# A change to a kernel

A Trainium2 kernel in raw Bass. Each change is traced through the code before it is run; then its result is given, and at the end why.

## The inputs

From the reference program:

~~~python
D_MODEL = 2048
BATCH = 1
SEQ = 256
DEPTH = 2
DEC_BATCH = 8
DEC_SEQ = 4
PAST_LEN = 2048
PAGE_SIZE = 128
N_MIXERS = 2
HEAD_SIZE = 64
N_HEADS = D_MODEL // HEAD_SIZE
DECAY_LORA = max(32, int(round(D_MODEL ** 0.5 * 1.8 / 32)) * 32)
AAA_LORA = max(32, int(round(D_MODEL ** 0.5 * 1.8 / 32)) * 32)
MV_LORA = max(32, int(round(D_MODEL ** 0.5 * 1.3 / 32)) * 32)
GATE_LORA = max(32, int(round(D_MODEL ** 0.8 * 0.6 / 32)) * 32)
GN_EPS = 64e-5
LN_EPS = 1e-5
POOL_WINDOWS = (2, 4, 8, 16)
POOL_GROUPS = len(POOL_WINDOWS)
POOL_GROUP_WIDTH = D_MODEL // POOL_GROUPS
POOL_BUF = max(POOL_WINDOWS) - 1
D_FF = int(math.ceil(8 * D_MODEL / 3 / 256)) * 256
ALPHA = (2 * DEPTH) ** 0.25
BETA = (8 * DEPTH) ** -0.25
N_RWKV = (DEPTH + N_MIXERS - 1) // N_MIXERS
N_POOL = DEPTH // N_MIXERS
kernel_name = "rwkv7_pool_interleaved_deepnorm_step"
_drawn_inputs = setup_inputs
def setup_inputs(seed: int = 0) -> dict:
    key = jax.random.key(seed)
    ks = iter(jax.random.split(key, 40))
    nrm = lambda shape, s: jax.random.normal(next(ks), shape, jnp.float32) * s
    D, H, N = D_MODEL, N_HEADS, HEAD_SIZE
    G, W = POOL_GROUPS, POOL_GROUP_WIDTH
    nv = max(N_RWKV - 1, 1)
    return {
        "x_prompt": nrm((BATCH, SEQ, D), 1.0),
        "x_sample": nrm((DEC_BATCH, DEC_SEQ, D), 1.0),
        "state_wkv": nrm((N_RWKV, DEC_BATCH, H, N, N), 0.3),
        "state_shift": nrm((N_RWKV, DEC_BATCH, D), 1.0),
        "state_pool": nrm((N_POOL, DEC_BATCH, POOL_BUF, D), 1.0),
        "ln_g": 1.0 + nrm((DEPTH, 2, D), 0.05),
        "ln_b": nrm((DEPTH, 2, D), 0.02),
        "rw_mu": jax.random.uniform(next(ks), (N_RWKV, 6, D), jnp.float32),
        "rw_wr": nrm((N_RWKV, D, D), D ** -0.5),
        "rw_wk": nrm((N_RWKV, D, D), D ** -0.5),
        "rw_wv": nrm((N_RWKV, D, D), D ** -0.5),
        "rw_wo": nrm((N_RWKV, D, D), D ** -0.5 * BETA),
        "rw_w0": jax.random.uniform(next(ks), (N_RWKV, D), jnp.float32, -3.0, 1.0),
        "rw_w1": nrm((N_RWKV, D, DECAY_LORA), D ** -0.5),
        "rw_w2": nrm((N_RWKV, DECAY_LORA, D), 0.1 * DECAY_LORA ** -0.5),
        "rw_a0": nrm((N_RWKV, D), 0.1),
        "rw_a1": nrm((N_RWKV, D, AAA_LORA), D ** -0.5),
        "rw_a2": nrm((N_RWKV, AAA_LORA, D), 0.3 * AAA_LORA ** -0.5),
        "rw_v0": nrm((nv, D), 0.1),
        "rw_v1": nrm((nv, D, MV_LORA), D ** -0.5),
        "rw_v2": nrm((nv, MV_LORA, D), 0.3 * MV_LORA ** -0.5),
        "rw_g1": nrm((N_RWKV, D, GATE_LORA), D ** -0.5),
        "rw_g2": nrm((N_RWKV, GATE_LORA, D), GATE_LORA ** -0.5),
        "rw_kk": 0.85 + nrm((N_RWKV, D), 0.05),
        "rw_ka": 1.0 + nrm((N_RWKV, D), 0.05),
        "rw_rk": nrm((N_RWKV, H, N), 0.1),
        "rw_gn_g": 1.0 + nrm((N_RWKV, D), 0.05),
        "rw_gn_b": nrm((N_RWKV, D), 0.02),
        "pool_w": nrm((N_POOL, G, W, W), W ** -0.5 * BETA),
        "pool_scale": 1.0 + nrm((N_POOL, D), 0.1),
        "ffn_w_in": nrm((DEPTH, D, 2 * D_FF), D ** -0.5),
        "ffn_w_down": nrm((DEPTH, D_FF, D), D_FF ** -0.5 * BETA),
    }
def setup_inputs(seed=0):
    import zlib
    import numpy as np
    out = dict(_drawn_inputs(seed))
    spreads = {}
    factors = {'rw_w1': 5.821, 'rw_w2': 5.273, 'rw_kk': 12.206, 'rw_gn_g': 5.953, 'rw_gn_b': 21.806}
    for name, (base, spread) in spreads.items():
        noise = np.random.default_rng([zlib.crc32(name.encode()), seed]).standard_normal(out[name].shape)
        drawn = base * np.exp(spread * noise) if base else spread * noise
        out[name] = jnp.asarray(drawn.astype(out[name].dtype))
    for name, factor in factors.items():
        out[name] = (out[name] * factor).astype(out[name].dtype)
    return out
~~~

## The kernel

This version passes the check below. Parts that the changes do not touch are left out, as marked.

~~~python
from contextlib import ExitStack
import numpy as np
import concourse.bass as bass
from concourse import mybir
F32 = mybir.dt.float32
F32R = mybir.dt.float32r
ACT = mybir.ActivationFunctionType
ALU = mybir.AluOpType
D = 2048
SEQ = 256
NSEQ, NSTEP = 8, 4
NS = NSEQ * NSTEP
T = SEQ + NS
# ... lines 14 to 16 left out
P = 128
KC = D // P
FC = FF // P
HG = FC // 2
HH2 = HG // 2
# ... lines 22 to 25 left out
LN_EPS = 1e-5
GN_EPS = 64e-5
DECAY = -float(np.exp(-0.5))
CH = 64
SLAB = dict(first=4, ffn0=24, pool=176, ffn1=180)
OUT = dict(first=0, o=20, ffn0=36, pool=156, ffn1=172)
FFN_SLABS, FFN_OUTS = 76, 60
# ... lines 33 to 45 left out
MU_ROW = dict(r=0, w=1, k=2, v=3, a=4, g=5)
# ... lines 47 to 84 left out
    def __init__(self, eng, sem, per=0):
        self.eng, self.sem, self.per, self.i, self.n = eng, sem, per, 0, 0
# ... lines 87 to 93 left out
def build(nc, x_prompt, x_sample, state_wkv, state_shift, state_pool, ln_g, ln_b, rw_mu, rw_wr, rw_wk, rw_wv,
# ... lines 95 to 98 left out
    with ctx:
        base = (nc.sbuf_base + 31) // 32 * 32
        place = {}
        def at(name, shape, dt, offset):
            n = 4
            for s in shape[1:]:
                n *= s
            place[name] = (offset, offset + n)
            return nc.alloc_sbuf_tensor_at(name, shape, dt, offset=base + offset)
        def after(name):
            return place[name][1]
        def sem(name):
            return ctx.enter_context(nc.semaphore(name))
        RAW = at("RAW", [P, 4, 2048], F32, 0)
        WH = at("WH", [P, 2, 2048], F32R, after("RAW"))
        WL = at("WL", [P, 2, 2048], F32R, after("WH"))
        X = at("X", [P, KC, T + 1], F32, after("WL"))
        XPS = at("XPS", [P, KC, NS], F32, after("X"))
        PAR = at("PAR", [P, 3 * P], F32, after("XPS"))
        OMU = at("OMU", [P, 96], F32, after("PAR"))
        CP = at("CP", [P, 4 * P], F32, after("OMU"))
        TM = at("TM", [P, 2, T], F32, after("CP"))
        LHH = at("LHH", [P, 4, T], F32R, after("TM"))
        LHL = at("LHL", [P, 4, T], F32R, after("LHH"))
        MH = [None, None]
        ML = [None, None]
        MH[0] = at("MH0", [P, KC, T], F32R, after("LHL"))
        ML[0] = at("ML0", [P, KC, T], F32R, after("MH0"))
        MH[1] = at("MH1", [P, KC, T], F32R, after("ML0"))
# ... lines 128 to 150 left out
        off = [0]
# ... lines 152 to 185 left out
        hid = place["MH1"][0]
        HH = at("HH", [P, HG, T], F32R, hid)
        HL = at("HL", [P, HG, T], F32R, after("HH"))
# ... lines 189 to 194 stand in the diff
        YN = at("YN", [P, KC, NS], F32, after("TR"))
        CI = at("CI", [P, 192], F32, max(after("YN"), after("HL")))
        DP = at("DP", [P, KC, T], F32, after("CI"))
        PAST = at("PAST", [P, D], F32, place["DP"][0])
        assert after("DP") <= after("XX")
        YROW = at("YROW", [P, 3, D], F32, place["LNS"][1])
        assert after("YROW") <= after("XX")
        PS = [ctx.enter_context(nc.psum_tensor(f"PS{i}", [P, 512], F32)) for i in range(8)]
        SUM = at("SUM", [P, T], F32, place["LHH"][0])
        IDN = CP[:, 0:P]
        AVG = CP[:, P:2 * P]
        HEADS = CP[:, 2 * P:3 * P]
        HEADAVG = CP[:, 3 * P:4 * P]
        cm = [0]
# ... lines 209 to 230 left out
        def par(name, c):
            return PAR[:, bass.ds(PCOL[name] + c, 1)]
# ... lines 233 to 246 left out
        slab_used = sem("slab_used")
        row_ready = sem("row_ready")
        out_free = sem("out_free")
# ... lines 250 to 276 left out
        final_stores = sem("final_stores")
# ... lines 278 to 356 left out
        def evicted(n):
            kind, at = OUTPUTS[n]
            return {"gate": (yg_ready, at + 1), "early": (early_ready, at + 1),
                    "late": (out_free, 4 + OUT["o"] + at + 1)}[kind]
        OUTPUTS = [("gate", c) for c in range(12)] + [("early", m) for m in range(KC)] + [("gate", c) for c in range(12, 16)]
# ... lines 362 to 370 stand in the diff
            sp.dma_start(CP[:, :], c_perm).then_inc(const_in, 16)
            for b in range(4):
                cols = slice(b * 512, (b + 1) * 512)
                sp.dma_start(XROW[:, b, 0:2, :], x_prompt[0][:, cols].rearrange("(a p) n -> p a n", p=P))\
# ... lines 375 to 377 left out
                sp.dma_start(XROW[NS:NS + NSEQ, b, 2, :], state_shift[0][:, cols]).then_inc(xrow_in[b], 16)
            def slab(s, slot, dst, src):
                sp.wait_ge(lo_ready, s + 1)
                sp.dma_start(dst, src).then_inc(raw_landed[slot], 16)
            for n, name in enumerate(FIRST):
# ... lines 383 to 390 left out
                if n == 3:
                    sp.wait_ge(x_ready, KC)
                    sp.dma_start(XKEEP, X[:, :, 1:T + 1]).then_inc(xkept, 16)
            sp.wait_ge(mt_ready, 5 * KC)
            def fetch(p):
                for j in range(PIECES):
                    slot = j % 3
                    sp.wait_ge(pc_lo, p * PIECES + (j + 1))
                    cs = bass.ds(p * P, P)
# ... lines 400 to 417 left out
            for e, (kind, m, a) in enumerate(UNITS):
# ... lines 419 to 426 left out
                if e == len(UNITS) - 1:
                    sp.wait_ge(wkv_done, 2)
# ... lines 429 to 432 left out
            def ffn(layer):
                w_down = ffn_w_down[layer]
                for g in range(2):
# ... lines 436 to 439 left out
                    with sp.Fori(0, KC // 2) as i:
                        for j in range(4):
                            r0 = (g * HG + (j % 2) * HH2) * P
                            slab(s + 2 * HG + 4 * i + j, j,
                                 RAW[:, j, 0:HH2 * P].rearrange("p (k m) -> p k m", k=HH2),
                                 w_down[r0:r0 + HH2 * P, bass.ds((2 * i + j // 2) * P, P)]
                                 .rearrange("(k p) m -> p k m", p=P))
            ffn(0)
            for j in range(4):
# ... lines 449 to 456 stand in the diff
            for j in range(4):
                pool.sem_inc(raw_landed[j], 16)
            pool.sem_inc(hi_ready, SLAB["first"])
            pool.sem_inc(lo_ready, SLAB["first"] + 4)
            pool.sem_inc(slab_used, SLAB["first"] + 2)
            pool.sem_inc(out_free, 4)
# ... lines 463 to 508 left out
            pool.wait_ge(slab_used, 2 + SLAB["ffn0"])
# ... lines 510 to 515 left out
                    results(z, i, True)
            for z in pairs:
                results(z, KC // 2 - 1, False)
# ... lines 519 to 549 stand in the diff
                pe.matmul(out, wh, xh, start=first, stop=False)
                pe.matmul(out, wh, xl, start=False, stop=False)
                return pe.matmul(out, wl, xh, start=False, stop=last)
            def take_slab(s):
                pe.wait_ge(lo_ready, s + 5)
            def take_bank(o):
                pe.wait_ge(out_free, o + 1)
# ... lines 557 to 609 left out
            def pair(z, p, i, part, done):
# ... lines 611 to 622 left out
                if part == DENSE:
                    def ready(steps, step, turn=0):
# ... lines 625 to 676 left out
                if part == FRONT:
# ... lines 678 to 707 left out
                    for t in range(2):
                        for h in range(2):
                            for r in range(2):
                                cs = slice(t * P + r * CH, t * P + (r + 1) * CH)
# ... lines 712 to 730 left out
                for lv in LEVELS[part]:
# ... lines 732 to 739 left out
                    if lv == 1:
                        for h in range(2):
                            pe.matmul(PA[lo32(h), 128:128 + HN], z.SM[hi32(h), 0:NS], z.TS[hi32(h), 2, :],
                                      start=True, stop=True)
                        for h in range(2):
                            ins = pe.matmul(PA[hr[h], 192:192 + NS], z.TS[lo32(h), 0, :], z.STT[lo32(h), :],
# ... lines 746 to 753 stand in the diff
                        await_step(z.dve, "uvx", i)
                        for h in range(2):
# ... lines 756 to 846 left out
            def units():
# ... lines 848 to 854 left out
                for e, (kind, m, a) in enumerate(UNITS):
                    pe.wait_ge(pc_lo, 3 + ALL + e + 1)
                    slot = e % SLOTS
                    if kind == "gate":
                        for c in range(2):
                            take_output(n)
                            for k in range(2):
                                cs = slice((2 * k + c) * P, (2 * k + c + 1) * P)
# ... lines 863 to 883 left out
            turns("pe", pair, out)
            for _ in out:
# ... lines 886 to 895 stand in the diff
                    for c in range(KC):
                        g = c // 4
# ... lines 898 to 908 stand in the diff
                    o0 = OUT[f"ffn{layer}"] + g * FFN_OUTS
                    def up(j, k):
                        return three(PS[j][:, 0:T], WH[:, j % 2, k * P:(k + 1) * P], WL[:, j % 2, k * P:(k + 1) * P],
                                     MH[0][:, k, :], ML[0][:, k, :], k == 0, k == KC - 1)
# ... lines 913 to 918 left out
                    if g == 0:
                        take_slab(s0 + 1)
                        take_bank(o0 + 1)
                        for k in range(KC):
                            pe.wait_ge(ln["lo"], HALVED[lnk] + k + 1)
# ... lines 924 to 932 left out
                    s1, o1 = s0 + 2 * HG, o0 + 2 * HG
                    hidden_before = 2 + (2 * layer + g) * HG
                    pe.wait_ge(hl_ready, hidden_before + HH2)
                    def outputs(i, js):
                        for j in js:
                            c = 4 * i + j // 2
                            take_slab(s1 + 8 * i + j)
                            if j % 2 == 0:
                                take_bank(o1 + c)
                            for k in range(HH2):
                                kk = (j % 2) * HH2 + k
                                if kk == HG - 1 and isinstance(i, int):
                                    pe.wait_ge(hl_ready, hidden_before + HG)
                                ins = three(PS[j // 2][:, 0:T], WH[:, j % 2, k * P:(k + 1) * P],
# ... lines 947 to 971 stand in the diff
                take_slab(SLAB["pool"] + j)
                for m in range(4):
                    o = OUT["pool"] + 4 * j + m
                    take_bank(o)
                    for k in range(4):
                        c = k * 512 + m * P
# ... lines 978 to 997 stand in the diff
        def _(act):
            def hi(q, j, s, n=2048, rows=P):
                act.wait_ge(raw_landed[j], 16 * (q + 1))
                act.wait_ge(slab_used, s + 1)
                act.activation(WH[0:rows, j % 2, 0:n], RAW[0:rows, j, 0:n], ACT.Copy).then_inc(hi_ready, 1)
            def mix_hi(name, c):
# ... lines 1004 to 1008 left out
                act.activation(MH[m][:, c, :], mixed, ACT.Copy).then_inc(mixhi_ready, 1)
            for c in range(KC):
                act.wait_ge(x_turned, c + 1)
                act.activation(X[:, c, 1:T + 1], PS[c % 6][:, 0:T], ACT.Copy).then_inc(x_ready, 1)
            act.wait_ge(omu_ready, 1)
            widths = [KC * DL if name in ("w", "a") else 2048 for name in FIRST]
            def first_hi(n):
                s = SLAB["first"] + n
                if n == 2:
                    act.wait_ge(raw_landed[s % 4], 16 * (s // 4 + 1))
                    act.activation(RH[:, :], RAW[:, s % 4, :], ACT.Copy).then_inc(hi_ready, 1)
                    return
                hi(s // 4, s % 4, s, widths[n])
            def low_rank(j, n, rows, f):
                act.wait_ge(slab_used, SLAB["first"] + 2 + n + 1)
# ... lines 1024 to 1078 left out
                        act.wait_ge(z.ndve.sem, z.ndve.value("cen", done))
                        z.nact.done(act.activation(z.YT, one(R, chunk(z, done)), ACT.Square), "sq")
                    if step == "var":
                        act.wait_ge(z.npe.sem, z.npe.value("var", done))
                        z.nact.done(act.activation(z.YT, PC[:, 0:T], ACT.Copy, bias=GN_EPS), "var")
                    if step == "sd":
                        act.wait_ge(z.nact.sem, z.nact.value("var", done))
# ... lines 1086 to 1188 left out
            def last_mix(c):
                if c % 4 == 0:
                    act.wait_ge(*place_given("v", c))
                act.activation(MIXV[:, c, :], X[:, c, 1:T + 1], ACT.Copy,
                               scale=OMU[:, MU_ROW["v"] * KC + c:MU_ROW["v"] * KC + c + 1]).then_inc(tm_ready, 1)
# ... lines 1194 to 1207 left out
            def units():
                unit_hi(2)
                n = 0
                for e in range(len(UNITS) + 1):
                    unit_hi(e + AHEAD)
                    if e:
                        kind, m, a = UNITS[e - 1]
                        if kind == "gate":
                            for c in range(2 * m, 2 * m + 2):
                                act.wait_ge(yg_ready, c + 1)
                                act.activation(MH[0][:, c, :], R[:, c, :], ACT.Copy).then_inc(ygh_ready, 1)
                        if kind == "early" and a == EARLY - 1:
                            act.wait_ge(pc_used, 3 + ALL + e)
                            act.activation(OP[:, m, :], (D0, D1)[m % 2][:, 0:T], ACT.Copy).then_inc(early_ready, 1)
# ... lines 1222 to 1224 left out
            for _ in out:
                pass
# ... lines 1227 to 1249 stand in the diff
                    s0 = SLAB[f"ffn{layer}"] + g * FFN_SLABS
                    o0 = OUT[f"ffn{layer}"] + g * FFN_OUTS
                    def up(i, last):
                        for j in range(4):
                            hi(s0 // 4 + i + (j + 2) // 4, (j + 2) % 4, s0 + 4 * i + j + 2,
                               HH2 * P if last and j >= 2 else 2048)
                            if j % 2:
# ... lines 1257 to 1261 left out
                                act.activation(TM[:, b, :], PS[j - 1][:, 0:T], ACT.Sigmoid).then_inc(sg_ready, 1)
                                act.wait_ge(hid_ready, n + 1)
                                act.activation(HH[:, bass.ds(hc, 1), :].rearrange("p a t -> p (a t)"), TM[:, b, :],
                                               ACT.Copy).then_inc(hh_ready, 1)
                    with act.Fori(0, HG // 2 - 1) as i:
# ... lines 1267 to 1283 stand in the diff
                act.activation(MH[0][:, gs, :], DP[:, gs, :], ACT.Copy).then_inc(pl["hi"], 1)
            def pool_alpha(g):
                xs = X[:, 4 * g:4 * g + 4, 1:T + 1]
                act.wait_ge(pl["trT"], g + 1)
                act.activation(xs, xs, ACT.Copy, scale=ALPHA).then_inc(pl["alpha"], 1)
# ... lines 1289 to 1292 left out
            for q in range(4):
                act.wait_ge(pl["trT"], q + 1)
                act.activation(TR[:, q * 512:(q + 1) * 512], PS[(7, 5)[q % 2]][0:48, :], ACT.Copy).then_inc(tr_ready, 1)
            pool_hi(1)
            pool_alpha(1)
            act.wait_ge(tr_ready, 4)
# ... lines 1299 to 1303 left out
            pool_hi(3)
            pool_slab(3)
# ... lines 1306 to 1315 stand in the diff
                dve.wait_ge(hi_ready, s + 1)
                dve.tensor_tensor(WL[0:rows, j % 2, 0:n], RAW[0:rows, j, 0:n], WH[0:rows, j % 2, 0:n].bitcast(F32),
                                  ALU.subtract).then_inc(lo_ready, 1)
            def mix(name, c):
                row = MU_ROW[name] * KC + c
                if MIX[name] * KC + c >= 2:
                    dve.wait_ge(mixlo_ready, MIX[name] * KC + c - 1)
                dve.scalar_tensor_tensor(out=TM[:, c % 2, :], in0=XX[:, c, :], scalar=PAR[:, row:row + 1],
                                         in1=X[:, c, 1:T + 1], op0=ALU.mult, op1=ALU.add).then_inc(mt_ready, 1)
# ... lines 1325 to 1330 left out
            dve.memset(X[:, :, 0:1], 0.0).then_inc(edge_ready, 1)
            dve.wait_ge(edge_ready, 1)
            for c in range(KC):
# ... lines 1334 to 1339 left out
                if c % 4 == 3:
                    cs = slice(c - 3, c + 1)
# ... lines 1342 to 1424 left out
                        dve.wait_ge(z.npe.sem, z.npe.value("mean", done))
                        dve.wait_ge(z.dve.sem, z.dve.value("yout", done))
                        z.ndve.done(dve.tensor_tensor(y, y, PB[:, 0:T], ALU.subtract), "cen")
                    if step == "rest":
                        dve.wait_ge(z.nact.sem, z.nact.value("sd", done))
# ... lines 1430 to 1432 left out
                        z.ndve.done(dve.tensor_tensor(y, y, z.BON, ALU.add), "done")
# ... lines 1434 to 1459 left out
                    link(dve.tensor_tensor_scan(z.CS[:, :], NOTSTART, z.SG, 0.0, ALU.mult, ALU.add), "cs")
# ... lines 1461 to 1590 left out
            def units():
# ... lines 1592 to 1596 left out
                for e in range(len(UNITS) + 2):
# ... lines 1598 to 1602 left out
                    if 0 < e <= len(UNITS):
# ... lines 1604 to 1607 left out
                                dve.wait_ge(z.ndve.sem, z.ndve.value("done", c // 2))
# ... lines 1609 to 1614 left out
                        if kind == "late":
                            dve.wait_ge(pc_used, 3 + ALL + e)
                            dve.tensor_tensor(X[:, m, 1:T + 1], X[:, m, 1:T + 1], (D0, D1)[m % 2][:, 0:T], ALU.add)\
                               .then_inc(out_free, 1)
                    unit_lo(e + AHEAD)
                    b = e - (len(UNITS) - KC)
                    if 0 <= b < 4:
                        cs = slice(4 * b, 4 * b + 4)
# ... lines 1623 to 1625 left out
                        dve.scalar_tensor_tensor(out=X[:, cs, 1:T + 1], in0=X[:, cs, 1:T + 1], scalar=ALPHA,
                                                 in1=OP[:, cs, :], op0=ALU.mult, op1=ALU.add).then_inc(added, 1)
# ... lines 1628 to 1632 left out
                dve.wait_ge(z.ndve.sem, z.ndve.value("done", KC // 2 - 1))
            dve.sem_inc(wkv_done, 1)
            for _ in out:
# ... lines 1636 to 1664 stand in the diff
                    scaled(c + 3)
# ... lines 1666 to 1671 stand in the diff
                    o0 = OUT[f"ffn{layer}"] + g * FFN_OUTS
                    def up(i, last):
                        for j in range(4):
                            lo(s0 + 4 * i + j + 2, (j + 2) % 4, HH2 * P if last and j >= 2 else 2048)
                            if j % 2:
# ... lines 1677 to 1686 left out
                                dve.sem_inc(out_free, 2)
# ... lines 1688 to 1693 left out
                    s1, o1 = s0 + 2 * HG, o0 + 2 * HG
                    def down(i, j):
                        c = 4 * i + j // 2
                        dve.wait_ge(slab_used, s1 + 8 * i + j + 3)
                        if g == 0:
                            ins = dve.scalar_tensor_tensor(out=xcur(c), in0=xcur(c), scalar=ALPHA,
                                                           in1=PS[j // 2][:, 0:T], op0=ALU.mult, op1=ALU.add)
                        else:
                            ins = dve.tensor_tensor(xcur(c), xcur(c), PS[j // 2][:, 0:T], ALU.add)
                        ins.then_inc(out_free, 1)
                    with dve.Fori(0, KC // 4 - 1) as i:
                        for j in range(8):
                            if j % 2:
                                down(i, j)
# ... lines 1708 to 1717 stand in the diff
            def before_pool():
# ... lines 1719 to 1732 stand in the diff
            link(dve.tensor_copy(YT4[:, :, :, 0], new.rearrange("p c (b t) -> p c b t", t=NSTEP)[:, :, :, 0]))
            for t in (2, 3):
                dve.tensor_tensor(YT4[:, 4:KC, :, t], YT4[:, 4:KC, :, t], YT4[:, 4:KC, :, t - 2], ALU.add)\
# ... lines 1736 to 1740 left out
            def low(g):
                gs = slice(4 * g, 4 * g + 4)
                dve.wait_ge(pl["hi"], g + 1)
# ... lines 1744 to 1759 left out
            def outputs(j):
                dve.wait_ge(pl["alpha"], j + 1)
                for m in range(4):
                    n = 4 * j + m
                    dve.wait_ge(row_ready, n + 1)
                    dve.scalar_tensor_tensor(out=X[:, n, 1:T + 1], in0=PS[m][:, 0:T], scalar=par("scale", n),
                                             in1=X[:, n, 1:T + 1], op0=ALU.mult, op1=ALU.add).then_inc(out_free, 1)
# ... lines 1767 to 1783 left out
            outputs(2)
            lo(SLAB["pool"] + 4, 0)
            outputs(3)
# ... lines 1787 to 1801 stand in the diff
_OUTS = [(1, SEQ, D), (NSEQ, NSTEP, D), (1, 1, H, HN, HN), (1, 1, D), (1, 1, BUF, D), (1, NSEQ, H, HN, HN),
         (1, NSEQ, D), (1, NSEQ, BUF, D)]
# ... lines 1804 to 1819 left out
~~~

## The check

Each version is built for the chip and then run in the instruction-level simulator with its race detector on. The run must end, and the outputs must be finite and agree with the reference within bounds. A version can fail by a data race, a semaphore race, a deadlock, NaN or inf, wrong values, a read of memory that it has not written, or a refusal by the build. The simulator fills memory that was never written with NaN and refuses most reads of bytes that still belong to an earlier tile. The race detector takes semaphore waits and drains, with what follows from them, as order. Queue order serves between TensorE's matmuls and transposes, except in the row-tile case below; on another engine it does not order a compute instruction's write after an earlier compute instruction's read, whatever the distance. It also counts as data races, when nothing orders them, two engines on one PSUM bank and 32-partition quadrant, reads included; two matmuls from different row tiles of one tiling mode into one bank and quadrant; and two Pool instructions in which different Q7 cores both read or both write the same 16 partitions, the cores being counted from each operand's start partition. A wait on an engine's compute instruction covers its earlier compute instructions. Most reads of SBUF or PSUM bytes last written under another tensor's name are refused, padding included.

## Change 1, to the kernel above

~~~diff
--- before.py
+++ after.py
@@ -189,6 +189,8 @@
         assert after("HL") <= after("XX")
         SQ = at("SQ", [P, KC, T], F32, hid)
         LNS = at("LNS", [P, 2, T], F32, after("SQ"))
+        SQS = at("SQS", [P, KC, T], F32, place["MH0"][0])
+        CMS = at("CMS", [P, 3, T], F32, place["ML0"][0])
         EP = [at("EP0", [P, KC, BUF + SEQ], F32, hid)]
         EP.append(at("EP1", [P, KC, BUF + SEQ], F32, after("LNS")))
         TR = at("TR", [48, D], F32, after("EP1"))
@@ -362,9 +364,19 @@
         OUTPUTS += [("late", m) for m in range(KC)]
         ln = {n: sem("ln_" + n) for n in ("x", "mean", "cen", "sq", "var", "sd", "rstd", "scaled", "done", "lo", "sum")}
         HALVED = {0: 0, 2: KC}
+        st = {n: sem("st_" + n) for n in ("x", "c", "cm", "fix", "shift", "sq", "tree", "all", "mean", "cen", "d2", "var",
+                                          "v", "sd", "rstd", "z", "done", "done2")}
+        LAST_OUT = {1: 4 + OUT["ffn0"] + 2 * FFN_OUTS - KC, 3: 4 + OUT["ffn1"] + 2 * FFN_OUTS - KC}
         pl = {n: sem("pool_" + n) for n in ("pastT", "ext", "d", "hi", "lo", "trT", "self", "alpha")}
         tr_stored = sem("tr_stored")
         yt = {n: sem("yt_" + n) for n in ("T", "free")}
+        past_in, inv_in, tr_ready = sem("past_in"), sem("inv_in"), sem("tr_ready")
+        yrow_dve, yrow_act = sem("yrow_dve"), sem("yrow_act")
+        YACT = [4, 5, 6, 8, 10]
+        YDVE = [z for z in range(12) if z not in YACT]
+        YBANK = [0, 1, 2, 3, 6, 7]
+        def turned_out(z):
+            return (yrow_act, YACT.index(z) + 1) if z in YACT else (yrow_dve, YDVE.index(z) + 1)
         block = ctx.enter_context(nc.Block())
         @block.sync
         def _(sp):
@@ -449,8 +461,16 @@
                 slab(SLAB["pool"] + j, j, RAW[:, j, :].rearrange("p (k m) -> p k m", k=4),
                      pool_w[0, j].rearrange("(k p) m -> p k m", p=P))
             ffn(1)
-        past_in, inv_in, tr_ready = sem("past_in"), sem("inv_in"), sem("tr_ready")
-        yrow_ready = sem("yrow_ready")
+            for q in range(4):
+                cs = slice(q * 512, (q + 1) * 512)
+                for z in (3 * q, 3 * q + 1):
+                    sp.wait_ge(*turned_out(z))
+                sp.dma_start(y_prompt[0].rearrange("(a p) d -> p a d", p=P)[:, :, cs], YROW[:, 0:2, cs])\
+                  .then_inc(final_stores, 16)
+                sp.wait_ge(*turned_out(3 * q + 2))
+                sp.dma_start(y_sample.rearrange("b t d -> (b t) d")[:, cs], YROW[0:NS, 2, cs])\
+                  .then_inc(final_stores, 16)
+            sp.wait_ge(final_stores, 16 * 8)
         @block.gpsimd
         def _(pool):
             pool.sem_inc(x_bank_free, 6)
@@ -519,31 +539,35 @@
             pool.sem_inc(wkv_done, 1)
             pool.wait_ge(wkv_done, 2)
             pool.dma_start(X[:, :, 1:T + 1], XKEEP).then_inc(xback, 16)
-            def sums(k, n, ready, at):
+            def sums(ready, at):
                 for c in range(KC):
                     pool.wait_ge(ready, at + c + 1)
                     if c == 0:
-                        if k:
-                            pool.wait_ge(ln["mean"], k)
                         ins = pool.tensor_copy(SUM[:, :], X[:, 0, 1:T + 1])
                     else:
-                        pool.wait_ge(ln["x"], KC * n + c)
+                        pool.wait_ge(ln["x"], c)
                         ins = pool.tensor_tensor(SUM[:, :], SUM[:, :], X[:, c, 1:T + 1], ALU.add)
                     ins.then_inc(ln["x"], 1)
-            sums(0, 0, out_free, 4 + OUT["o"])
+            def shifted_sums(k):
+                n = k // 2
+                for c in range(KC - 1):
+                    pool.wait_ge(out_free, LAST_OUT[k] + c + 1)
+                    if c == 0:
+                        pool.wait_ge(ln["mean"] if n == 0 else st["mean"], 1)
+                        ins = pool.tensor_copy(SUM[:, :], X[:, 0, 1:T + 1])
+                    else:
+                        pool.wait_ge(st["x"], 15 * n + c)
+                        if c == 12:
+                            pool.wait_ge(st["fix"], n + 1)
+                            pool.wait_ge(st["shift"], 4 * n + 4)
+                        ins = pool.tensor_tensor(SUM[:, :], SUM[:, :], X[:, c, 1:T + 1], ALU.add)
+                    ins.then_inc(st["x"], 1)
+            sums(out_free, 4 + OUT["o"])
             pool.dma_start(PAST[0:NSEQ * BUF, :], state_pool[0].rearrange("b t d -> (b t) d")).then_inc(past_in, 16)
             pool.dma_start(CI[:, :], c_inv).then_inc(inv_in, 16)
-            sums(1, 1, out_free, 4 + OUT["ffn0"] + 2 * FFN_OUTS - KC)
+            shifted_sums(1)
             pool.wait_ge(stores, 16 * 3)
-            sums(3, 2, out_free, 4 + OUT["ffn1"] + 2 * FFN_OUTS - KC)
-            for q in range(4):
-                cs = slice(q * 512, (q + 1) * 512)
-                pool.wait_ge(yrow_ready, 3 * q + 3)
-                pool.dma_start(y_prompt[0].rearrange("(a p) d -> p a d", p=P)[:, :, cs], YROW[:, 0:2, cs])\
-                    .then_inc(final_stores, 16)
-                pool.dma_start(y_sample.rearrange("b t d -> (b t) d")[:, cs], YROW[0:NS, 2, cs])\
-                    .then_inc(final_stores, 16)
-            pool.wait_ge(final_stores, 16 * 8)
+            shifted_sums(3)
         @block.tensor
         def _(pe):
             def three(out, wh, wl, xh, xl, first, last):
@@ -746,8 +770,8 @@
                                             start=True, stop=True)
                     if lv == 2:
                         await_step(z.act, "qt", i)
-                        for h in range(2):
-                            for b in range(NSEQ):
+                        for b in range(NSEQ):
+                            for h in range(2):
                                 ins = pe.matmul(PA[hr[h], 320 + b * 8:320 + (b + 1) * 8], z.S0T[hr[h], b, :], z.WR[hr[h], b, :],
                                                 start=True, stop=True)
                     if lv == 3:
@@ -886,10 +910,25 @@
                 pass
             def layer_norm(k):
                 if k == 2:
-                    mean_of(3)
+                    mean_of(range(13, KC))
                 else:
-                    pe.wait_ge(ln["x"], KC * (k + 1 if k < 2 else k))
+                    pe.wait_ge(ln["x"], KC)
                     pe.matmul(PS[4][:, 0:T], AVG, SUM[:, :], start=True, stop=True).then_inc(ln["mean"], 1)
+                for q in range(4):
+                    pe.wait_ge(ln["sq"], 4 * (k // 2) + q + 1)
+                    for c in range(4 * q, 4 * q + 4):
+                        ins = pe.matmul(PS[5][:, 0:T], AVG, SQ[:, c, :], start=c == 0, stop=c == KC - 1)
+                ins.then_inc(ln["var"], 1)
+            def shifted_norm(k):
+                n = k // 2
+                pe.wait_ge(st["x"], 15 * n + 15)
+                pe.matmul(PS[4][:, 0:T], AVG, SUM[:, :], start=True, stop=False)
+                pe.wait_ge(st["all"], n + 1)
+                pe.matmul(PS[5][:, 0:T], AVG, SQS[:, 0, :], start=True, stop=False)
+                pe.wait_ge(out_free, LAST_OUT[k] + KC)
+                pe.matmul(PS[4][:, 0:T], AVG, X[:, KC - 1, 1:T + 1], start=False, stop=True).then_inc(st["mean"], 1)
+                pe.wait_ge(st["sq"], 6 * n + 6)
+                pe.matmul(PS[5][:, 0:T], AVG, SQS[:, KC - 1, :], start=False, stop=True).then_inc(st["var"], 1)
                 if k == 1:
                     pe.wait_ge(past_in, 16)
                     pe.wait_ge(inv_in, 16)
@@ -898,11 +937,6 @@
                         ins = pe.matmul(PS[6][:, c * NS:(c + 1) * NS], PAST[0:NSEQ * BUF, c * P:(c + 1) * P],
                                         CI[0:NSEQ * BUF, 64 + g * NS:64 + (g + 1) * NS], start=True, stop=True)
                     ins.then_inc(pl["pastT"], 1)
-                for q in range(4):
-                    pe.wait_ge(ln["sq"], 4 * k + q + 1)
-                    for c in range(4 * q, 4 * q + 4):
-                        ins = pe.matmul(PS[5][:, 0:T], AVG, SQ[:, c, :], start=c == 0, stop=c == KC - 1)
-                ins.then_inc(ln["var"], 1)
             def ffn(layer, lnk):
                 for g in range(2):
                     s0 = SLAB[f"ffn{layer}"] + g * FFN_SLABS
@@ -947,25 +981,31 @@
                                             WL[:, j % 2, k * P:(k + 1) * P], HH[:, kk, :], HL[:, kk, :],
                                             kk == 0, kk == HG - 1)
                             ins.then_inc(slab_used, 1)
+                            if g == 1 and isinstance(i, int) and i > 0 and j == 0:
+                                pe.wait_ge(st["x"], 15 * layer + 12)
+                                pe.matmul(PS[4][:, 0:T], AVG, SUM[:, :], start=True, stop=True).then_inc(st["c"], 1)
                     outputs(0, range(8))
-                    with pe.Fori(1, KC // 4) as i:
+                    with pe.Fori(1, KC // 4 - g) as i:
                         outputs(i, range(8))
+                    if g == 1:
+                        outputs(KC // 4 - 1, range(8))
             layer_norm(0)
             ffn(0, 0)
-            layer_norm(1)
-            pe.wait_ge(ln["done"], 2 * KC)
+            shifted_norm(1)
+            pe.wait_ge(st["done"], 14)
+            pe.wait_ge(st["done2"], 2)
             for q in range(4):
                 if q >= 2:
                     pe.wait_ge(tr_ready, q - 1)
                 for c in range(4):
                     ins = pe.transpose(PS[(7, 5)[q % 2]][0:48, c * P:(c + 1) * P], X[:, 4 * q + c, T + 1 - 48:T + 1], IDN)
                 ins.then_inc(pl["trT"], 1)
-            def mean_of(j):
-                for n in range(4 * j, 4 * j + 4):
+            def mean_of(chunks):
+                for n in chunks:
                     pe.wait_ge(out_free, 4 + OUT["pool"] + n + 1)
                     ins = pe.matmul(PS[4][:, 0:T], AVG, X[:, n, 1:T + 1], start=n == 0, stop=n == KC - 1)
-                if j == 3:
-                    ins.then_inc(ln["mean"], 1)
+                    if n == KC - 1:
+                        ins.then_inc(ln["mean"], 1)
             pe.wait_ge(out_free, OUT["pool"] + 4)
             for j in range(4):
                 pe.wait_ge(pl["lo"], j + 1)
@@ -978,20 +1018,24 @@
                         ins = three(PS[m][:, 0:T], WH[:, j % 2, c:c + P], WL[:, j % 2, c:c + P],
                                     MH[0][:, 4 * j + k, :], ML[0][:, 4 * j + k, :], k == 0, k == 3)
                     ins.then_inc(row_ready, 1)
+                    if j == 3:
+                        mean_of(((8, 9), (10, 11), (), (12,))[m])
                 pe.drain().then_inc(slab_used, 1)
-                if j:
-                    mean_of(j - 1)
+                if j in (1, 2):
+                    mean_of(range(4 * j - 4, 4 * j))
             layer_norm(2)
             ffn(1, 2)
-            layer_norm(3)
+            shifted_norm(3)
             for q in range(4):
-                pe.wait_ge(ln["done"], 3 * KC + 4 * q + 4)
+                pe.wait_ge(st["done"], 14 + min(4 * q + 4, 14))
+                if q == 3:
+                    pe.wait_ge(st["done2"], 4)
                 for a, n in enumerate((P, P, NS)):
                     z = 3 * q + a
-                    if z >= 2:
-                        pe.wait_ge(yrow_ready, z - 1)
+                    if z >= 6:
+                        pe.wait_ge(*turned_out(z - 6))
                     for c in range(4):
-                        ins = pe.transpose(PS[6 + z % 2][0:n, c * P:(c + 1) * P],
+                        ins = pe.transpose(PS[YBANK[z % 6]][0:n, c * P:(c + 1) * P],
                                            X[:, 4 * q + c, 1 + a * P:1 + a * P + n], IDN)
                     ins.then_inc(yt["T"], 1)
         @block.scalar
@@ -1227,23 +1271,22 @@
             q = SLAB["ffn0"] // 4
             hi(q, 0, SLAB["ffn0"])
             hi(q, 1, SLAB["ffn0"] + 1)
-            def layer_norm(k, halves):
+            def layer_norm(k):
                 for q in range(4):
-                    act.wait_ge(ln["cen"], 4 * k + q + 1)
+                    act.wait_ge(ln["cen"], 4 * (k // 2) + q + 1)
                     if q == 0:
                         act.activation(LNS[:, 1, 0:1], IDN[:, 0:1], ACT.Sqrt)
                     act.activation(SQ[:, 4 * q:4 * q + 4, :], X[:, 4 * q:4 * q + 4, 1:T + 1], ACT.Square)\
                        .then_inc(ln["sq"], 1)
-                act.wait_ge(ln["var"], k + 1)
+                act.wait_ge(ln["var"], k // 2 + 1)
                 act.activation(LNS[:, 0, :], PS[5][:, 0:T], ACT.Copy, bias=LN_EPS).then_inc(ln["sd"], 1)
-                act.wait_ge(ln["sd"], 2 * k + 1)
+                act.wait_ge(ln["sd"], 2 * (k // 2) + 1)
                 act.activation(LNS[:, 0, :], LNS[:, 0, :], ACT.Sqrt).then_inc(ln["sd"], 1)
                 with act.Fori(0, KC) as c:
-                    act.wait_ge(ln["scaled"], k * KC + c + 1)
+                    act.wait_ge(ln["scaled"], k // 2 * KC + c + 1)
                     xc = X[:, bass.ds(c, 1), 1:T + 1].rearrange("p a t -> p (a t)")
-                    if halves:
-                        act.activation(MH[0][:, bass.ds(c, 1), :].rearrange("p a t -> p (a t)"), xc, ACT.Identity,
-                                       bias=par("ln_b", k * KC + c))
+                    act.activation(MH[0][:, bass.ds(c, 1), :].rearrange("p a t -> p (a t)"), xc, ACT.Identity,
+                                   bias=par("ln_b", k * KC + c))
                     act.activation(xc, xc, ACT.Identity, bias=par("ln_b", k * KC + c)).then_inc(ln["done"], 1)
             def ffn(layer, n_after):
                 for g in range(2):
@@ -1267,17 +1310,58 @@
                         up(i, False)
                     up(HG // 2 - 1, True)
                     s1 = s0 + 2 * HG
-                    with act.Fori(0, KC // 2 - 1) as i:
+                    with act.Fori(0, KC // 2 - 1 - g) as i:
                         for j in range(4):
                             hi(s1 // 4 + i + (j + 2) // 4, (j + 2) % 4, s1 + 4 * i + j + 2, HH2 * P)
+                    if g == 1:
+                        shifted_down(layer, s1)
+                        continue
                     for j in range(4):
                         i = KC // 2 - 1
-                        if j >= 2 and g == 1 and n_after == 0:
-                            continue
                         hi(s1 // 4 + i + (j + 2) // 4, (j + 2) % 4, s1 + 4 * i + j + 2, HH2 * P if j < 2 else 2048)
-            layer_norm(0, True)
+            def squares(a, b):
+                act.activation(SQS[:, a:b, :], X[:, a:b, 1:T + 1], ACT.Square).then_inc(st["sq"], 1)
+            def shifted_down(n, s1):
+                def next_hi(j):
+                    hi((s1 + j) // 4, j % 4, s1 + j, HH2 * P if j < 32 else 2048)
+                act.activation(CMS[:, 2, 0:1], IDN[:, 0:1], ACT.Sqrt)
+                next_hi(26)
+                act.wait_ge(st["c"], n + 1)
+                act.activation(CMS[:, 0, :], PS[4][:, 0:T], ACT.Copy, scale=4.0 / 3.0).then_inc(st["cm"], 1)
+                next_hi(27)
+                next_hi(28)
+                act.wait_ge(st["shift"], 4 * n + 1)
+                squares(0, 4)
+                next_hi(29)
+                act.wait_ge(st["shift"], 4 * n + 2)
+                squares(4, 8)
+                next_hi(30)
+                act.wait_ge(st["shift"], 4 * n + 3)
+                squares(8, 12)
+                next_hi(31)
+                act.wait_ge(st["shift"], 4 * n + 4)
+                squares(12, 14)
+                act.wait_ge(out_free, LAST_OUT[2 * n + 1] + 15)
+                squares(14, 15)
+                if n == 0:
+                    next_hi(32)
+            def shifted_norm(k):
+                n = k // 2
+                act.wait_ge(out_free, LAST_OUT[k] + KC)
+                squares(15, 16)
+                act.wait_ge(st["mean"], n + 1)
+                act.activation(CMS[:, 2, :], PS[4][:, 0:T], ACT.Square).then_inc(st["d2"], 1)
+                act.wait_ge(st["v"], n + 1)
+                act.activation(CMS[:, 1, :], CMS[:, 1, :], ACT.Sqrt).then_inc(st["sd"], 1)
+                if k == 1:
+                    hi(SLAB["pool"] // 4, 1, SLAB["pool"] + 1)
+                for c in range(14):
+                    act.wait_ge(st["z"], 4 * n + c // 4 + 1)
+                    act.activation(X[:, c, 1:T + 1], X[:, c, 1:T + 1], ACT.Identity, scale=par("ln_g", k * KC + c),
+                                   bias=par("ln_b", k * KC + c)).then_inc(st["done"], 1)
+            layer_norm(0)
             ffn(0, 2048)
-            layer_norm(1, False)
+            shifted_norm(1)
             def pool_hi(g):
                 gs = slice(4 * g, 4 * g + 4)
                 act.wait_ge(pl["d"], g + 1)
@@ -1306,10 +1390,16 @@
             pool_alpha(3)
             pool_slab(4)
             pool_slab(5)
-            layer_norm(2, True)
+            layer_norm(2)
             ffn(1, 0)
-            layer_norm(3, False)
+            shifted_norm(3)
             act.wait_ge(tr_stored, 32)
+            for z in YACT:
+                q, a = z // 3, z % 3
+                n = (P, P, NS)[a]
+                act.wait_ge(yt["T"], z + 1)
+                act.activation(YROW[0:n, a, q * 512:(q + 1) * 512], PS[YBANK[z % 6]][0:n, :], ACT.Copy)\
+                   .then_inc(yrow_act, 1)
         @block.vector
         def _(dve):
             def lo(s, j, n=2048, rows=P):
@@ -1636,29 +1726,25 @@
                 pass
             def xcur(c):
                 return X[:, bass.ds(c, 1), 1:T + 1].rearrange("p a t -> p (a t)")
-            def layer_norm(k, halves, beside=None):
-                dve.wait_ge(ln["mean"], k + 1)
+            def layer_norm(k, beside):
+                n = k // 2
+                dve.wait_ge(ln["mean"], n + 1)
                 for q in range(4):
                     xs = X[:, 4 * q:4 * q + 4, 1:T + 1]
                     dve.tensor_tensor(xs, xs, PS[4][:, 0:T].unsqueeze(1).broadcast_to([P, 4, T]), ALU.subtract)\
                        .then_inc(ln["cen"], 1)
-                if beside is not None:
-                    beside()
-                dve.wait_ge(ln["sd"], 2 * k + 2)
+                beside()
+                dve.wait_ge(ln["sd"], 2 * n + 2)
                 dve.reciprocal(LNS[:, 1, :], LNS[:, 0, :]).then_inc(ln["rstd"], 1)
-                dve.wait_ge(ln["rstd"], k + 1)
-                dve.wait_ge(ln["cen"], 4 * k + 4)
+                dve.wait_ge(ln["rstd"], n + 1)
+                dve.wait_ge(ln["cen"], 4 * n + 4)
                 def scaled(c):
                     dve.scalar_tensor_tensor(out=xcur(c), in0=xcur(c), scalar=par("ln_g", k * KC + c),
                                              in1=LNS[:, 1, :], op0=ALU.mult, op1=ALU.mult).then_inc(ln["scaled"], 1)
                 def low(c):
-                    dve.wait_ge(ln["done"], k * KC + c + 1)
+                    dve.wait_ge(ln["done"], n * KC + c + 1)
                     dve.tensor_tensor(one(ML[0], c), xcur(c), one(MH[0], c).bitcast(F32), ALU.subtract)\
                        .then_inc(ln["lo"], 1)
-                if not halves:
-                    with dve.Fori(0, KC) as c:
-                        scaled(c)
-                    return
                 for c in range(3):
                     scaled(c)
                 with dve.Fori(0, KC - 3) as c:
@@ -1666,6 +1752,51 @@
                     low(c)
                 for c in range(KC - 3, KC):
                     low(c)
+            def four(q):
+                return X[:, 4 * q:4 * q + 4, 1:T + 1]
+            def every(row):
+                return row.unsqueeze(1).broadcast_to([P, 4, T])
+            def shift(n, q):
+                if q == 0:
+                    dve.wait_ge(st["cm"], n + 1)
+                    dve.scalar_tensor_tensor(out=SUM[:, :], in0=CMS[:, 0, :], scalar=-12.0, in1=SUM[:, :], op0=ALU.mult,
+                                             op1=ALU.add).then_inc(st["fix"], 1)
+                if q == 3:
+                    dve.wait_ge(out_free, LAST_OUT[2 * n + 1] + 14)
+                dve.tensor_tensor(four(q), four(q), every(CMS[:, 0, :]), ALU.subtract).then_inc(st["shift"], 1)
+            def gather(n, step, squared, a, b, size):
+                dve.wait_ge(st["sq"], 6 * n + squared)
+                if step:
+                    dve.wait_ge(st["tree"], 5 * n + step)
+                dve.tensor_tensor(SQS[:, a:a + size, :], SQS[:, a:a + size, :], SQS[:, b:b + size, :], ALU.add)\
+                   .then_inc(st["all"] if step == 5 else st["tree"], 1)
+            def shifted_norm(k):
+                n = k // 2
+                def centred(q):
+                    dve.tensor_tensor(four(q), four(q), every(PS[4][:, 0:T]), ALU.subtract).then_inc(st["cen"], 1)
+                def scaled(q):
+                    dve.wait_ge(st["cen"], 4 * n + q + 1)
+                    dve.tensor_tensor(four(q), four(q), every(CMS[:, 0, :]), ALU.mult).then_inc(st["z"], 1)
+                dve.wait_ge(st["mean"], n + 1)
+                centred(0)
+                dve.wait_ge(st["d2"], n + 1)
+                dve.wait_ge(st["var"], n + 1)
+                dve.scalar_tensor_tensor(out=CMS[:, 1, :], in0=PS[5][:, 0:T], scalar=LN_EPS, in1=CMS[:, 2, :], op0=ALU.add,
+                                         op1=ALU.subtract).then_inc(st["v"], 1)
+                centred(1)
+                dve.wait_ge(st["sd"], n + 1)
+                dve.reciprocal(CMS[:, 0, :], CMS[:, 1, :]).then_inc(st["rstd"], 1)
+                dve.wait_ge(st["rstd"], n + 1)
+                scaled(0)
+                scaled(1)
+                centred(2)
+                centred(3)
+                scaled(2)
+                scaled(3)
+                dve.wait_ge(st["z"], 4 * n + 4)
+                for c in (14, 15):
+                    dve.tensor_scalar(xcur(c), xcur(c), par("ln_g", k * KC + c), par("ln_b", k * KC + c), ALU.mult, ALU.add)\
+                       .then_inc(st["done2"], 1)
             def ffn(layer, n_after):
                 for g in range(2):
                     s0 = SLAB[f"ffn{layer}"] + g * FFN_SLABS
@@ -1708,10 +1839,23 @@
                             lo(s1 + 8 * i + j + 2, (j + 2) % 4, HH2 * P)
                     for j in range(8):
                         i = KC // 4 - 1
-                        if j % 2:
+                        if j % 2 and (j < 7 or g == 0):
                             down(i, j)
+                        if g == 1 and j == 6:
+                            gather(layer, 3, 4, 0, 12, 2)
+                            gather(layer, 4, 4, 0, 1, 1)
+                            gather(layer, 5, 5, 0, 14, 1)
                         if not (j >= 6 and g == 1 and n_after == 0) and not (j == 7 and g == 1):
                             lo(s1 + 8 * i + j + 2, (j + 2) % 4, HH2 * P if j < 6 else 2048)
+                        if g == 1 and j in (1, 2, 3, 4):
+                            shift(layer, j - 1)
+                        if g == 1 and j == 4:
+                            gather(layer, 0, 2, 0, 4, 4)
+                        if g == 1 and j == 5:
+                            gather(layer, 1, 3, 0, 8, 4)
+                            gather(layer, 2, 3, 0, 2, 2)
+                    if g == 1:
+                        down(KC // 4 - 1, 7)
             def first_slabs():
                 lo(SLAB["ffn0"], 0)
                 lo(SLAB["ffn0"] + 1, 1)
@@ -1719,14 +1863,16 @@
                 lo(SLAB["pool"] + 1, 1)
                 dve.memset(EP[1][:, :, 0:BUF], 0.0)
                 dve.memset(X[:, :, 0:1], 0.0).then_inc(pl["ext"], 1)
-            layer_norm(0, True, first_slabs)
+            layer_norm(0, first_slabs)
             ffn(0, 2048)
-            layer_norm(1, False, before_pool)
+            shifted_norm(1)
+            before_pool()
             link = Chain(dve, pl["self"])
             dve.wait_ge(pl["ext"], 1)
             dve.wait_ge(pl["pastT"], 1)
             dve.wait_ge(inv_in, 16)
-            dve.wait_ge(ln["done"], 2 * KC)
+            dve.wait_ge(st["done"], 14)
+            dve.wait_ge(st["done2"], 2)
             new = X[:, :, SEQ + 1:T + 1]
             YT4 = YN[:, :, :].rearrange("p c (b t) -> p c b t", t=NSTEP)
             link(dve.tensor_tensor(YN[:, :, 1:NS], new[:, :, 1:NS], new[:, :, 0:NS - 1], ALU.add))
@@ -1787,15 +1933,15 @@
             def after_pool():
                 lo(SLAB["pool"] + 5, 1)
             dve.wait_ge(out_free, 4 + OUT["pool"] + KC)
-            layer_norm(2, True, after_pool)
+            layer_norm(2, after_pool)
             dve.wait_ge(tr_stored, 32)
             ffn(1, 0)
-            layer_norm(3, False)
-            for q in range(4):
-                for a, n in enumerate((P, P, NS)):
-                    z = 3 * q + a
-                    dve.wait_ge(yt["T"], z + 1)
-                    dve.tensor_copy(YROW[0:n, a, q * 512:(q + 1) * 512], PS[6 + z % 2][0:n, :]).then_inc(yrow_ready, 1)
+            shifted_norm(3)
+            for z in YDVE:
+                q, a = z // 3, z % 3
+                n = (P, P, NS)[a]
+                dve.wait_ge(yt["T"], z + 1)
+                dve.tensor_copy(YROW[0:n, a, q * 512:(q + 1) * 512], PS[YBANK[z % 6]][0:n, :]).then_inc(yrow_dve, 1)
 _INS = ["x_prompt", "x_sample", "state_wkv", "state_shift", "state_pool", "ln_g", "ln_b", "rw_mu", "rw_wr", "rw_wk",
         "rw_wv", "rw_wo", "rw_w0", "rw_w1", "rw_w2", "rw_a0", "rw_a1", "rw_a2", "rw_g1", "rw_g2", "rw_kk", "rw_ka",
         "rw_rk", "rw_gn_g", "rw_gn_b", "pool_w", "pool_scale", "ffn_w_in", "ffn_w_down"]
~~~

### Trace

1. The hunks, in order.
 - New aliases: `SQS` on MH0, `CMS` on ML0.
 - New `st` semaphores, `LAST_OUT`, `yrow_dve`/`yrow_act`, and `YBANK` (banks 0,1,2,3,6,7).
 - The sync engine takes over the final y stores.
 - Pool gets `shifted_sums`, which covers 15 chunks.
 - The `lv == 2` loop nest is swapped.
 - PE: `layer_norm` for k 0 and 2, `shifted_norm` for k 1 and 3, an extra PS[4] matmul inside the last down group, a spread `mean_of`, and the final transposes over six banks.
 - ACT: `shifted_down`, `squares`, `shifted_norm`, and part of the YROW copies.
 - DVE: `shift`, `gather`, `shifted_norm`, changed positions in the down tail, and the remaining YROW copies.

2. Space. `SQS` has MH0's shape (16·288·4 = 18432 bytes) and `CMS` takes 3456 bytes of ML0. Neither grows the total. ACT first writes `CMS[:, 2, 0:1]` after slab waits that cover the up matmuls reading ML0. Every later read of `CMS` rows 0, 1 and 2 follows a full-row write under that name.

3. Slab numbering. HG = 22, so s1 = 24+76+44 = 144 for layer 0 and 300 for layer 1, both multiples of 4. The ACT Fori for g = 1 runs 6 trips and ends at slab s1+25. `next_hi` covers 26 to 31, plus 32 for n = 0. s1+32 = 176 is the pool slab, and 177 follows in `shifted_norm`. No slab is skipped or repeated.

4. Does the extra matmul deadlock? At i = 3, j = 0 PE increments `slab_used`, then waits `st["x"]` ≥ 15·layer+12. Pool needs outputs 0 to 11. `down(2, 7)` supplies output 11 and waits only for slab s1+23. ACT's `next_hi(26)` needs slab 24, already counted. The chain x → c → cm → fix moves forward, so there is no cycle.

5. Arithmetic. `SUM` of 12 chunks times AVG times 4/3 gives the mean c over 1536 elements. `-12.0` times c is added to `SUM`, and the remaining chunks are summed after `shift` reaches 4n+4. Chunks 14 and 15 are shifted before their last output is added, which commutes. Variance is E[(x-c)²] + eps − d². The formula holds.

6. The gathers. The `sq` increments per norm are (0,4), (4,8), (8,12), (12,14), (14,15), (15,16), six in all. `tree` gets five and `all` gets one. Steps 0 to 5 wait sq 2, 3, 3, 4, 4, 5 and the previous tree count. The sums fold 0..14 into chunk 0, and PE adds chunk 15. The counts agree.

7. Is DVE's own in-place order kept in the tail? At i = 3, j = 4, `shift(layer, 3)` reads and writes X[12..15] and increments `st["shift"]` to 4n+4. The next gather waits sq ≥ 6n+2, which implies only shift ≥ 4n+2. At j = 5, `down(3, 5)` does `dve.wait_ge(slab_used, s1 + 8 * i + j + 3)`, which is slab 29, then reads and writes X[14]. Slab 29 depends on `lo` of slab 29, issued at j = 3, before `shift(3)`. Nothing waited on there covers `shift(3)`. A write to X[14] after an earlier read of it on DVE is therefore left to queue order, and the check does not accept that. `down(3, 7)` is different: the gather at j = 6 waits sq ≥ 6n+4, which follows shift 4n+4.

8. PSUM readers in `shifted_norm`. PE ends with `.then_inc(st["mean"], 1)` on PS[4]. ACT runs `act.wait_ge(st["mean"], n + 1)` and then `act.activation(CMS[:, 2, :], PS[4][:, 0:T], ACT.Square)`. DVE runs `dve.wait_ge(st["mean"], n + 1)` and then `centred(0)`, whose in1 is `every(PS[4][:, 0:T])`. Could one of them wait for the other? DVE's wait on `st["d2"]` stands after `centred(0)`. ACT's next wait tied to DVE is `st["v"]`, after its Square. ACT has no wait on `st["cen"]`. Both reads cover all 128 partitions of bank 4 and both are released by the same increment. The Trainium skill's PSUM page states that a ScalarE read with a VectorE read in one bank and quadrant raises PSUM_COLLISION, and the check counts reads too. Here n = 0 already meets it; n = 1 repeats it.

9. The neighbouring bank. PS[5] is read by DVE in the `v` instruction after `var`, and ACT does not read PS[5] in this norm. `centred(1)` comes after d2, so it has no partner. The conflict is confined to `centred(0)` against Square.

10. The final transposes. The first six units z use banks 0,1,2,3,6,7, whose earlier readers are covered by `st["done"]`/`st["done2"]`. From z = 6 PE waits `turned_out(z - 6)`. The sync engine waits each unit of its q before storing. YACT and YDVE together cover 0 to 11 once. `final_stores` totals 128. This part closes.

11. The loop swap at `lv == 2` writes the same disjoint columns, and only the order changes. In the pool phase, `mean_of` covers chunks 0-3, 4-7, then (8,9), (10,11), (12), then 13-15. The start flag falls at n = 0 and the stop flag at 15. Each is complete.

12. Forecast. Steps 1 to 6, 10 and 11 give no deadlock, bad value or refused operand. The X[14] overlap in step 7 lies earlier in the program and is unordered. The PS[4] reads of step 8 are released by one increment with nothing between the two engines, so the pair is unordered on every schedule. Both are data races, and the run should be reported as one.

Verdict before the run: it fails with a data race (chance of passing: 4 in 100).

### Result

The version failed with a data race.

~~~text
RaceCondition: Single-core race (core 0)
READ(X_52) without proper synchronization with prior op WRITE(X_52) which is DVE instruction #1939, but this READ is only synchronized with DVE instructions through #1936.
Prior Instruction I-20949 : DVE TensorTensor wait:S[out_free]>=158 out=[dt.float32@X_52_set+3469:[[4624, 128], [289, 4], [1, 288]]] in=[dt.float32@X_52_set+3469:[[4624, 128], [289, 4], [1, 288]], dt.float32@CMS_176_set:[[864, 128], [0, 4], [1, 288]]] op=AluOpType.subtract  update:S[st_shift]++1
Current Instruction I-20953 : DVE TensorTensor wait:S[slab_used]>=176 out=[dt.float32@X_52_set+4047:[[4624, 128], [1, 288]]] in=[dt.float32@X_52_set+4047:[[4624, 128], [1, 288]], dt.float32@PS2_set:[[512, 128], [1, 288]]] op=AluOpType.add  update:S[out_free]++1
~~~

## Trying a fix

Step 7 found it: I-20949 is `shift(0, 3)`, I-20953 is `down(3, 5)`, and offset 4047 is 14·289+1. The add needs `st["shift"]` ≥ 4·layer+4. Step 8's bank 4 reads need order too: `st["d2"]` awaited before `centred(0)` suffices.

~~~diff
--- before.py
+++ after.py
@@ -1779,6 +1779,6 @@
                     dve.tensor_tensor(four(q), four(q), every(CMS[:, 0, :]), ALU.mult).then_inc(st["z"], 1)
                 dve.wait_ge(st["mean"], n + 1)
+                dve.wait_ge(st["d2"], n + 1)
                 centred(0)
-                dve.wait_ge(st["d2"], n + 1)
                 dve.wait_ge(st["var"], n + 1)
                 dve.scalar_tensor_tensor(out=CMS[:, 1, :], in0=PS[5][:, 0:T], scalar=LN_EPS, in1=CMS[:, 2, :], op0=ALU.add,
@@ -1840,4 +1840,6 @@
                     for j in range(8):
                         i = KC // 4 - 1
+                        if g == 1 and j == 5:
+                            dve.wait_ge(st["shift"], 4 * layer + 4)
                         if j % 2 and (j < 7 or g == 0):
                             down(i, j)
~~~

`shift(layer, 3)` stands at j = 4, so the new wait can always be met. ACT's Square needs only `st["mean"]` and its own earlier work, whose last `out_free` count comes from `down(3, 7)`, so awaiting `st["d2"]` first forms no cycle. No count or space changes. The remaining risk is a further unordered pair in left-out code, hidden until now; the printed chains recount cleanly. Chance of passing: 85 in 100.

The patched version passed the check.

The run confirms that the two waits together clear the check; the patched version was not run on a chip. The wait on `st["shift"]` cures the reported race and adds only the order that pair lacked. Awaiting `st["d2"]` keeps the two `PS[4]` reads apart and gives up the overlap of `centred(0)` with ACT's Square. Neither hunk was tested alone, so the need for the second rests on the code and the rule.

## Why change 1 failed

The deciding rule for `X` is the check's: waits and drains count as order, VectorE queue order does not. Before the change no block-wide `shift` stood between the per-chunk adds, and the norm that followed was released through Pool's sums of every chunk.

For bank 4 the rule is the check's and the PSUM page's: two engines may not access one bank and quadrant together, reads included. Before the change only DVE read `PS[4]` in the norm.

On a chip the harm of the first race is unclear. The Trainium skill's VectorE page measured stale same-engine read-after-write, but says that one intervening DVE op removed it, and a gather stands between here. It also says AWS's compiler wants a semaphore for such a pair. The two reads of `PS[4]`, if they overlap, are the collision that step 8 cites.

The trace in hindsight. The forecast was right, and step 7 decided it. It is incomplete in one point: it rests on "A write to X[14] after an earlier read", while the message reports the read after the shift's write.

Step 5 relies on the contents of `AVG`, which are not printed.

Step 8 holds too: `centred(0)` and the Square are released by the same `st["mean"]` increment. That it would be reported by itself was not run, since the failing run stopped at the earlier pair and the patched version orders both.

To carry over. When a block-wide in-place update is slotted between per-chunk updates on VectorE, trace the next wait back to the exact DVE instruction it covers. Also check that two engines released by one increment do not access the same PSUM bank and quadrant, reads included, with no order between them.
